# A multi-layer token network with attention, gated linear attention and MLP stages

A Trainium2 kernel in Tile, and a series of changes to it. Each change is traced through the code, then its result is given.

`Net` keeps 512 tokens in `xt` and their transposed activations as an F32R pair, `xh` and `xl`. Most projections stream weight chunks by DMA, split them into `wh` and `wl`, and let `mm3` accumulate three products per k block in PSUM banks, which ScalarE and VectorE then evacuate. In `layer_b` the decay goes through a 16-column projection into `al`, a second matmul with `wa` into `pz[h]`, and a scan into `b`; `ada` returns six pieces that fill rows of the DRAM tile `net.mod`. The framework derives all semaphores from the tile accesses, and the `bufs` count of each tag limits how many of its tiles are live.

## The kernel

This version passes the check below. Parts that the changes do not touch are left out, as marked.

~~~python
from contextlib import ExitStack, contextmanager
import numpy as np
import concourse.bass as bass
import concourse.tile as tile
from concourse import mybir
from concourse.masks import make_identity
from concourse._compat import with_exitstack
F32 = mybir.dt.float32
F32R = mybir.dt.float32r
I32 = mybir.dt.int32
AF = mybir.ActivationFunctionType
ALU = mybir.AluOpType
AX = mybir.AxisListType
PSUM = bass.MemoryType.PSUM
ORDER_A = "S2 V S3 V S1 Q0 Q0 B1 A00 B2 Q1 A01 A10 A20 B3 Q1 A30 A11 A21 X A31 O O O O".split()
ORDER_2 = [x.split() for x in ("VM VM AQ AQ KV KV W C",
                               "A1 A2 A3 C A0 C C OG OG",
                               "G M00 M01 F F M10 F M11 M20 M21 F F M30 F M31 F F")]
P = 128
S = 512
NT = S // P
D = 1024
KB = D // P
ALPHA = 4.0 ** 0.25
NEG = -1.0e30
TAKEN = -3.0e38
TWO_PI = 2.0 * np.pi
class Net:
    def __init__(self, ctx, tc, ins, out):
        self.tc, self.nc, self.ins, self.out = tc, tc.nc, ins, out
        nc = self.nc
        self.cp = ctx.enter_context(tc.tile_pool(name="cp", bufs=1))
        self.wp = ctx.enter_context(tc.tile_pool(name="wp", bufs=2))
        self.sp = ctx.enter_context(tc.tile_pool(name="sp", bufs=4))
        self.pp = ctx.enter_context(tc.tile_pool(name="pp", bufs=2, space=PSUM))
        self.new_xt()
        self.xh = self.cp.tile([P, KB, S], F32R, name="xT_hi")
        self.xl = self.cp.tile([P, KB, S], F32R, name="xT_lo")
        self.ident = self.cp.tile([P, P], F32, name="ident")
        make_identity(nc, self.ident)
        self.identr = self.cp.tile([P, P], F32R, name="identr")
# ... lines 42 to 44 left out
    def new_xt(self):
        self.xt = self.cp.tile([P, NT, D], F32, tag="xt", name="x_tok")
    @contextmanager
    def urgent(self):
        was = self.tc.cur_priority
        self.tc.cur_priority = start = -1000000 + self.nurgent
        yield
        self.nurgent += self.tc.cur_priority - start
        self.tc.cur_priority = was
    def const(self, val):
        if val not in self.epst:
            t = self.cp.tile([P, 1], F32, name=f"c{len(self.epst)}")
            self.nc.vector.memset(t, float(val))
            self.epst[val] = t
        return self.epst[val]
    def mm(self, ps, lt, rt, first, last):
        self.nc.tensor.matmul(ps, lt, rt, start=first, stop=last)
    def mm3(self, ps, lh, ll, rh, rl, first, last):
        self.mm(ps, lh, rh, first, False)
        self.mm(ps, lh, rl, False, False)
        self.mm(ps, ll, rh, False, last)
    def lo(self, out, x, hi, eng=None):
        (eng or self.nc.vector).tensor_tensor(out, x, hi.bitcast(F32), op=ALU.subtract)
    def hi(self, out, x):
        self.nc.scalar.activation(out, x, AF.Copy)
    def split(self, hi, lo, x):
        self.hi(hi, x)
        self.lo(lo, x, hi)
    def bank(self, tag="t", dt=F32):
        return self.pp.tile([P, 512], dt, tag=tag, bufs={"a": 3, "t": 2, "s": 2, "o": 1}[tag], name="ps_" + tag)
    def wraw(self, srcs, kb, n, name="w"):
        with self.urgent():
            raw = self.wp.tile([P, 2048], F32, tag="raw", name=name + "r")[:, : kb * n]
            rv = raw.rearrange("p (k n) -> p k n", k=kb)
            for psl, ap in srcs:
                self.nc.sync.dma_start(rv[psl], ap)
        return raw, rv
    def wsplit(self, raw, kb, n, name="w", pieces=2):
        with self.urgent():
            wh = self.wp.tile([P, 2048], F32R, tag="wh", name=name + "h")[:, : kb * n]
            wl = self.wp.tile([P, 2048], F32R, tag="wl", name=name + "l")[:, : kb * n]
            step = -(-kb // pieces)
            for i, k0 in enumerate(range(0, kb, step)):
                sl = slice(k0 * n, min(kb, k0 + step) * n)
                self.hi(wh[:, sl], raw[:, sl])
                self.lo(wl[:, sl], raw[:, sl], wh[:, sl], self.nc.gpsimd if i % 2 == 0 else self.nc.vector)
        return (wh.rearrange("p (k n) -> p k n", k=kb), wl.rearrange("p (k n) -> p k n", k=kb))
    def wchunk(self, w, r0, kb, c0, n):
        return self.wcols(w, r0, kb, [(c0, n)])
    def wcols(self, w, r0, kb, cols):
        n = sum(m for _, m in cols)
        with self.urgent():
            raw = self.wp.tile([P, 2048], F32, tag="raw", name="wr")[:, : kb * n]
# ... lines 98 to 103 left out
    def wchunk4(self, w, r0, c0):
        return self.wchunk(w, r0, 4, c0, 512)
    def wheads(self, w, r0, c0):
        raw, _ = self.wraw([(slice(64 * b, 64 * b + 64), w[r0 + b * 256 : r0 + b * 256 + 256, c0 : c0 + 512]
                             .rearrange("(r d) n -> d r n", d=64)) for b in range(2)], 4, 512)
        return self.wsplit(raw, 4, 512)
    def proj_tok(self, *args, **kw):
        for _ in self.proj_steps(*args, **kw):
            pass
    def proj_steps(self, ah, al, chunks, n, evac, tiles=range(NT), serial=False):
        tiles = list(tiles)
        nck = len(chunks)
# ... lines 116 to 132 left out
    def xk(self):
        return lambda k: self.xh[:, k, :], lambda k: self.xl[:, k, :]
    def wtok(self, w, *cols, r0=0):
        def mk(i):
            return lambda: (*self.wcols(w, r0 + i * 512, 4, cols), list(range(4 * i, 4 * i + 4)))
        return [mk(i) for i in range(2)]
    def proj_feat(self, w, c0, nblk, evac, late=False):
        xh, xl = self.xh, self.xl
        for b0 in range(0, nblk, 2):
            wh, wl = self.wchunk(w, 0, KB, c0 + b0 * P, 2 * P)
            ps = [self.bank("a") for _ in range(2)]
            parts = [slice(0, 3 * P), slice(3 * P, S)] if late and b0 == 0 else [slice(0, S)]
            for part in parts:
                for b in range(2):
                    sl = slice(b * P, (b + 1) * P)
                    for k in range(KB):
                        self.mm3(ps[b][:, part], wh[:, k, sl], wl[:, k, sl], xh[:, k, part], xl[:, k, part], k == 0, k == KB - 1)
                    if part is parts[-1]:
                        evac(b0 + b, ps[b])
    def transpose_half(self, src, oh, ol, t, half):
        ps = self.bank()
        for j in range(4):
            self.nc.tensor.transpose(ps[:, j * P : (j + 1) * P], src[:, j * P : (j + 1) * P], self.ident)
        pv = ps.rearrange("p (k n) -> p k n", k=4)
        sl = (slice(None), slice(4 * half, 4 * half + 4), slice(t * P, (t + 1) * P))
        self.split(oh[sl], ol[sl], pv)
    def bcast_row(self, dst, row):
        self.nc.sync.dma_start(dst, row.unsqueeze(0).to_broadcast([P, row.shape[0]]))
    def ln_stats(self, src, st, h):
        self.nc.vector.bn_stats(st[:, h, :], src[:, h * 512 : (h + 1) * 512])
    def ln_tile(self, src, st, t, g, b, parts=True):
        nc, sp = self.nc, self.sp
        mv = sp.tile([P, 2], F32, name="mv")
        nc.vector.bn_aggr(mv, st)
        sd = sp.tile([P, 1], F32, name="sd")
        nc.scalar.activation(sd, mv[:, 1:2], AF.Sqrt, bias=self.const(1e-5), scale=1.0)
        rs = sp.tile([P, 1], F32, name="rs")
# ... lines 170 to 177 left out
def rotary_tables(net, pool, positions, inv):
    nc = net.nc
    pi = pool.tile([NT, P], I32, name="pos_i")
    nc.scalar.dma_start(pi, positions[0].rearrange("(t p) -> t p", p=P))
    pr = pool.tile([NT, P], F32, name="pos_r")
# ... lines 183 to 185 left out
    pf = pool.tile([P, NT], F32, name="pos_f")
    nc.vector.tensor_copy(pf, pt[:, :NT])
    iv = pool.tile([P, 8], F32, name="inv")
    net.bcast_row(iv, inv)
    ang = pool.tile([P, NT, 8], F32, name="ang")
    nc.vector.tensor_tensor(ang, pf.unsqueeze(2).to_broadcast([P, NT, 8]),
                            iv.unsqueeze(1).to_broadcast([P, NT, 8]), op=ALU.mult)
    cc = pool.tile([P, NT, 16], F32, name="cc")
    ss = pool.tile([P, NT, 16], F32, name="ss")
# ... lines 195 to 199 left out
    for shift, dst, sgn in ((0.0, "s", 1.0), (0.25, "c", 1.0)):
        n = pool.tile([P, NT, 8], F32, name="n_" + dst)
# ... lines 202 to 204 left out
        r = pool.tile([P, NT, 8], F32, name="r_" + dst)
# ... lines 206 to 218 left out
def rotate(net, pool, src, H, t, cc, ss):
    nc = net.nc
    a = pool.tile([P, 8, 16], F32, name="rot_a")[:, :H, :]
    b = pool.tile([P, 8, 16], F32, name="rot_b")[:, :H, :]
    nc.vector.tensor_tensor(a, src[:, :, 0:16], cc[:, t, :].unsqueeze(1).to_broadcast([P, H, 16]), op=ALU.mult)
    nc.vector.tensor_tensor(b[:, :, 0:8], src[:, :, 8:16], ss[:, t, 0:8].unsqueeze(1).to_broadcast([P, H, 8]), op=ALU.mult)
    nc.vector.tensor_tensor(b[:, :, 8:16], src[:, :, 0:8], ss[:, t, 8:16].unsqueeze(1).to_broadcast([P, H, 8]), op=ALU.mult)
    nc.vector.tensor_tensor(a, a, b, op=ALU.add)
    return a
def split_rot(net, pool, src, rot, hi, lo, scale=None):
    nc = net.nc
    for sl, x in ((slice(16, 64), src[:, :, 16:64]), (slice(0, 16), rot)):
        if scale is None:
            net.split(hi[:, :, sl], lo[:, :, sl], x)
        else:
            nc.scalar.activation(hi[:, :, sl], x, AF.Copy, scale=scale)
            nc.vector.scalar_tensor_tensor(lo[:, :, sl], x, scale, hi[:, :, sl].bitcast(F32), op0=ALU.mult, op1=ALU.subtract)
def transpose_stack(net, st, n, dst_of):
    nc = net.nc
    for j0 in range(0, n, 4):
        m = min(4, n - j0)
        ps = net.bank("t", F32R)
        for j in range(m):
            nc.tensor.transpose(ps[:, j * P : (j + 1) * P], st[:, j0 + j, :], net.identr)
        v = ps[:, : m * P].bitcast(F32).rearrange("p (j n) -> p j n", j=m)
        nc.scalar.activation(dst_of(j0, m), v, AF.Copy)
def softmax_pv(net, pool, t, W, nkb, qT, kTh, kTl, v, g0, bias, oh, ol, kofs, pw=512, norm="aaaa"):
# ... lines 246 to 248 left out
    for gi in range(2):
        pt = pool.tile([P, NT, 4, P], F32, name="pt", bufs=2)
        for r in range(4):
# ... lines 252 to 255 left out
            mn = pool.tile([P, 1], F32, name="mn", bufs=4)
            pr = pool.tile([P, pw], F32, tag="prob", name="prob", bufs=4)[:, :W]
# ... lines 258 to 263 left out
            sm = pool.tile([P, 1], F32, name="sum", bufs=4)
            nc.scalar.activation(pr, src, AF.Exp, bias=mn, scale=-1.0, accum_out=sm)
            rc = pool.tile([P, 1], F32, name="rcp", bufs=4)
# ... lines 267 to 282 left out
def layer_a(net, first):
# ... lines 284 to 286 left out
    with tc.tile_pool(name="da", bufs=1) as da:
        caus = da.tile([P, P], F32, name="caus")
# ... lines 289 to 291 left out
        kTh = da.tile([P, 4, S], F32R, name="kTh")
        kTl = da.tile([P, 4, S], F32R, name="kTl")
        v = da.tile([P, NT, 4, 64], F32, name="v")
        qT = [net.cp.tile([P, 8, S], F32R, tag="xt", name="qT0"), da.tile([P, 8, S], F32R, name="qT1")]
        with tc.tile_pool(name="di", bufs=1) as di, tc.tile_pool(name="dr", bufs=2) as dr:
            cc, ss = rotary_tables(net, di, I["positions"], I["inv_a"])
            iq = da.tile([P, 8 * S], F32R, tag="iq", name="iq")
            iqT = iq[:, : 24 * P].rearrange("p (h n) -> p h n", h=8)
            ik = iq[:, 24 * P :].rearrange("p (a n) -> p a n", a=2)
            iws = di.tile([P, NT, 8], F32, name="iws")
            def ev_heads(dst, tofs, h0, scale):
                def f(t, ps):
                    v8 = ps.rearrange("p (h d) -> p h d", h=8)
                    rot = rotate(net, dr, v8, 8, t, cc, ss)
                    st = dr.tile([P, 10, 2, 64], F32R, tag="st", name="hst")[:, :8]
                    split_rot(net, dr, v8, rot, st[:, :, 0, :], st[:, :, 1, :], scale)
                    sv = st.rearrange("p h a d -> p h (a d)")
                    transpose_stack(net, sv, 8, lambda j0, m: dst[:, h0 + j0 : h0 + j0 + m, (t - tofs) * P : (t - tofs + 1) * P])
                return f
            net.proj_tok(*xk, [lambda: (*first, [0, 1, 2, 3]), net.wtok(w_in, (1536, 512))[1]], 512, ev_heads(iqT, 1, 0, None), tiles=range(1, NT))
            def ev_k(t, ps):
                nc.vector.tensor_scalar(iws[:, t, :], ps[:, 320:328], float(np.float32(8.0 ** -0.5)), None, op0=ALU.mult)
                k5 = ps[:, 0:320].rearrange("p (h d) -> p h d", h=5)
                rot = rotate(net, dr, k5, 5, t, cc, ss)
                st = dr.tile([P, 2, 5, 2, 64], F32R, tag="st", name="kst")
                split_rot(net, dr, k5, rot, st[:, 0, :, 0, :], st[:, 1, :, 0, :])
                nc.scalar.copy(st[:, 0, :, 1, :], st[:, 0, :, 0, :])
                nc.vector.tensor_copy(st[:, 1, :, 1, :], st[:, 1, :, 0, :])
                tsl = slice(t * P, (t + 1) * P)
                sv = st.rearrange("p a h b d -> p a h (b d)")
                transpose_stack(net, sv[:, :, 4, :], 2, lambda j0, m: ik[:, :, tsl])
                for a, dst in ((0, kTh), (1, kTl)):
                    transpose_stack(net, sv[:, a], 4, lambda j0, m: dst[:, j0 : j0 + m, tsl])
            net.proj_tok(*xk, net.wtok(w_in, (1024, 256), (2048, 72)), 328, ev_k)
            scs, bias = {}, {0: caus}
            def score(t):
                W = (t + 1) * P
                sc = scs[t] = di.tile([P, S], F32, name=f"sc{t}")[:, :W]
                for h in range(8):
# ... lines 331 to 334 left out
                    rl = di.tile([P, 576], F32, tag="prob", name="rl", bufs=4)[:, :W]
# ... lines 336 to 341 left out
            def best(t):
                sc = scs[t]
                for rnd in range(16):
                    m8 = dr.tile([P, 8], F32, name=f"m8_{t}")
                    nc.vector.max(m8, sc)
                    nc.vector.match_replace(sc, m8, sc, TAKEN)
                nc.vector.tensor_scalar(sc, sc, TAKEN, -NEG, op0=ALU.not_equal, op1=ALU.mult)
                bias[t] = sc
            def attend(t, gp):
                if gp == 0 and "oa" not in have:
                    have["oa"] = da.tile([P, 2, 4, S], F32R, tag="iq", name="oa")
                oh, ol = (have["oa"][:, 0], have["oa"][:, 1]) if gp == 0 else (net.xh, net.xl)
                softmax_pv(net, di, t, (t + 1) * P, t + 1, qT[gp], kTh, kTl, v, 2 * gp, bias[t], oh, ol, 4 * gp, 576, "dada")
            def reload():
                net.new_xt()
                for t in range(NT):
                    nc.sync.dma_start(net.xt[:, t, :], I["x"][0, t * P : (t + 1) * P, :])
# ... lines 359 to 374 left out
def load_ln(net, pool, g, b):
    gt = pool.tile([P, D], F32, name="ln_g")
    bt = pool.tile([P, D], F32, name="ln_b")
    net.bcast_row(gt, g)
    net.bcast_row(bt, b)
    return gt, bt
def out_part(net, w_o, ah, al):
    def ev(t, ps):
        net.nc.vector.scalar_tensor_tensor(net.xt[:, t, 0:512], net.xt[:, t, 0:512], ALPHA, ps, op0=ALU.mult, op1=ALU.add)
    return net.proj_steps(ah, al, [lambda: (*net.wheads(w_o, 0, 0), list(range(4)))], 512, ev, serial=True)
def out_ln(net, i, w_o, oa=None):
    nc, tc, I = net.nc, net.tc, net.ins
    with tc.tile_pool(name="ol", bufs=1) as op:
        g, b = load_ln(net, op, I["ln_mix_g"][i], I["ln_mix_b"][i])
        acc = op.tile([P, NT, D], F32, name="acc")
        st = op.tile([P, NT, 2, 6], F32, name="st")
        for c in range(2):
            def mk(gp):
                chunk = net.wchunk4 if oa is None else net.wheads
                return lambda: (*chunk(w_o, gp * 512, c * 512), list(range(4 * gp, 4 * gp + 4)))
            def ev(t, ps):
                sl = slice(c * 512, (c + 1) * 512)
                nc.vector.scalar_tensor_tensor(acc[:, t, sl], net.xt[:, t, sl], 1.0 if oa is not None and c == 0 else ALPHA, ps, op0=ALU.mult, op1=ALU.add)
                net.ln_stats(acc[:, t, :], st[:, t], c)
                if c == 1:
                    net.ln_tile(acc[:, t, :], st[:, t], t, g, b)
            xk = net.xk()
            if oa is not None:
                xk = [lambda k, i=i: oa[:, i, k, :] if k < 4 else net.xk()[i](k) for i in range(2)]
            net.proj_tok(*xk, [mk(1)] if oa is not None and c == 0 else [mk(0), mk(1)], 512, ev, serial=True)
def mlp(net, i, extra=None, parts=True, after=None):
    nc, tc, I = net.nc, net.tc, net.ins
    w_up, w_dn = I["mlp_w_up"][i], I["mlp_w_down"][i]
    with tc.tile_pool(name="ml", bufs=1) as mp:
        g, b = load_ln(net, mp, I["ln_mlp_g"][i], I["ln_mlp_b"][i])
        acc = mp.tile([P, NT, D], F32, name="acc")
        st = mp.tile([P, NT, 2, 6], F32, name="st")
        hh = mp.tile([P, 8, S], F32R, name="hh")
        hl = mp.tile([P, 8, S], F32R, name="hl")
        NC = 4
        for c in range(NC):
            def ev_up(j, ps):
                r = mp.tile([P, S], F32, name="relu", bufs=3)
                nc.scalar.activation(r, ps, AF.Relu)
                nc.vector.tensor_tensor(r, r, r, op=ALU.mult)
                net.split(hh[:, j, :], hl[:, j, :], r)
            net.proj_feat(w_up, c * 1024, 8, ev_up, late=c == 0)
            for n in range(2):
                sl = slice(n * 512, (n + 1) * 512)
                def ev(t, ps):
                    if c == 0:
                        nc.vector.scalar_tensor_tensor(acc[:, t, sl], net.xt[:, t, sl], ALPHA, ps, op0=ALU.mult, op1=ALU.add)
                    else:
                        nc.vector.tensor_tensor(acc[:, t, sl], acc[:, t, sl], ps, op=ALU.add)
                    if c == NC - 1:
                        net.ln_stats(acc[:, t, :], st[:, t], n)
                        if n == 1:
                            net.ln_tile(acc[:, t, :], st[:, t], t, g, b, parts)
                            if after is not None:
                                after(t)
                net.proj_tok(lambda k: hh[:, k, :], lambda k: hl[:, k, :], net.wtok(w_dn, (n * 512, 512), r0=c * 1024), 512, ev,
                             serial=c == NC - 1 and n == 1)
            if extra is not None and c < 3:
                for e in extra[2 * c : 2 * c + 2]:
                    e(mp)
def layer_b(net):
    nc, tc, I = net.nc, net.tc, net.ins
    w_in, w_o = I["b_w_in"][0], I["b_w_o"][0]
    xh, xl = net.xh, net.xl
    H, DV, C = 4, 256, P
    NCH = S // C
    with tc.tile_pool(name="gb", bufs=1) as gb, tc.tile_pool(name="gt", bufs=2) as gt:
        eye = gb.tile([P, P], I32, name="eye")
        nc.sync.dma_start(eye, I["eye"])
        masks = gb.tile([P, 7, C // 2], I32, name="masks")
        nc.sync.dma_start(masks, I["lvl"])
        b = gb.tile([P, H, S], F32, name="bcum")
        attn = gb.tile([P, H, S], F32, name="attnT")
        nc.gpsimd.memset(attn, 0.0)
        ones = gb.tile([P, C], F32, name="ones")
        nc.gpsimd.memset(ones, 1.0)
        gn = gb.tile([P, DV], F32, name="gn")
        net.bcast_row(gn, I["b_g_norm"][0])
        qT = gb.tile([P, H, S], F32, name="gqT")
        kT = gb.tile([P, H, S], F32, name="gkT")
        def ev_q(j, ps):
            nc.scalar.activation(qT[:, j, :], ps, AF.Copy, scale=float(np.float32(128.0 ** -0.5)))
        def ev_k(j, ps):
            nc.scalar.activation(kT[:, j, :], ps, AF.Copy)
        with net.urgent():
            wn = gb.tile([P, KB, 16], F32, name="wn")
            nc.gpsimd.dma_start(wn, w_in[:, 3072:3088].rearrange("(k p) n -> p k n", p=P))
            wnr = gb.tile([P, KB, 32], F32R, name="wnr")
            net.hi(wnr[:, :, 0:16], wn)
            net.lo(wnr[:, :, 16:32], wn, wnr[:, :, 0:16], nc.gpsimd)
        net.proj_feat(w_in, 0, 4, ev_q, late=True)
        wa = gt.tile([P, S], F32, tag="d", name="wa", bufs=3)
        for c in range(2):
            nc.sync.dma_start(wa[16 * c : 16 * c + 16, :], I["b_w_a2"][0])
        nc.sync.dma_start(wa[32:33, :], I["b_b_a"])
        al = gt.tile([P, S], F32, tag="x", name="al")
        nc.vector.memset(al[32:33, :], 1.0)
        ps = net.bank("a")
        for n, x in enumerate((xh, xl)):
            for k in range(KB):
                net.mm(ps[:32], wnr[:, k, :], x[:, k, :], n == 0 and k == 0, n == 1 and k == KB - 1)
        nc.vector.tensor_copy(al[:32], ps[:32])
        y = gb.tile([P, NT, D], F32, name="gy")
        e = y.rearrange("p t d -> p (t d)")[:, : H * S].rearrange("p (h s) -> p h s", h=H)
        pz = []
        for h in range(H):
            pz.append(net.bank("st"[h % 2]))
            nc.tensor.matmul(pz[h], wa[:33, h * P : (h + 1) * P], al[:33], start=True, stop=True)
            nc.scalar.activation(e[:, h], pz[h], AF.Abs)
        for f, kw in ((AF.Exp, dict(scale=-1.0)), (AF.Ln, dict(bias=net.const(1.0)))):
            for h in range(0, H, 2):
                nc.scalar.activation(e[:, h : h + 2], e[:, h : h + 2], f, **kw)
        for h in range(H):
            nc.vector.scalar_tensor_tensor(e[:, h], pz[h], 0.0, e[:, h], op0=ALU.min, op1=ALU.subtract)
            for c in range(NCH):
                sl = slice(c * C, (c + 1) * C)
                nc.vector.tensor_tensor_scan(b[:, h, sl], ones, e[:, h, sl], 0.0, op0=ALU.mult, op1=ALU.add)
        net.proj_feat(w_in, 512, 4, ev_k)
        for h in range(H):
            ps = net.bank("s")
            kq = gt.tile([P, S], F32, tag="x", name="kq")
            nc.gpsimd.tensor_tensor(kq, kT[:, h, :], qT[:, h, :], op=ALU.mult)
            for c in range(NCH):
                nc.tensor.matmul(ps[:, c : c + 1], kq[:, c * C : (c + 1) * C], ones[:, 0:1], start=True, stop=True)
            nc.vector.copy_predicated(attn[:, h, :].rearrange("p (c n) -> p c n", c=NCH), eye.unsqueeze(1).to_broadcast([P, NCH, C]),
                                      ps[:, :NCH].unsqueeze(2).to_broadcast([P, NCH, C]))
            for lv in range(7):
                hb = 64 >> lv
                nb = S // (2 * hb)
                v4 = lambda a: a.rearrange("p (n a b) -> p n a b", a=2, b=hb)
                bv = v4(b[:, h, :])
                ref = bv[:, :, 0, hb - 1 : hb].to_broadcast([P, nb, hb])
                d = gt.tile([P, S], F32, tag="d", name="d", bufs=3)
                x = gt.tile([P, S], F32, tag="x", name="x")
# ... lines 514 to 518 left out
                nc.vector.tensor_tensor(xv[:, :, 1, :], dv[:, :, 1, :], v4(qT[:, h, :])[:, :, 1, :], op=ALU.mult)
                ps = net.bank("s")
                m = nb // NCH
                for c in range(NCH):
                    nc.tensor.matmul(ps[:, c * 64 : c * 64 + 64], x[:, c * C : (c + 1) * C], xv[:, c * m : (c + 1) * m, 1, :], start=True, stop=True)
                fold = lambda a: a.rearrange("p (c n b) -> p c n b", c=NCH, b=hb)
                nc.vector.copy_predicated(
                    attn[:, h, :].rearrange("p (c n a b) -> p c n a b", c=NCH, a=2, b=hb)[:, :, :, 1, :],
                    masks[:, lv, :].rearrange("p (n b) -> p n b", b=hb).unsqueeze(1).to_broadcast([P, NCH, m, hb]),
                    fold(ps[:, : S // 2]))
        v = gb.tile([P, NT, D], F32, name="gv")
        ssq = gb.tile([P, NT, H], F32, name="ssq")
        for c in range(2):
            net.proj_tok(*net.xk(), net.wtok(w_in, (1024 + c * 512, 512)), 512,
                         lambda t, ps: nc.scalar.activation(v[:, t, c * 512 : (c + 1) * 512], ps, AF.Copy))
        st = [gb.tile([P, DV], F32, name=f"state{h}") for h in range(H)]
        def chunk(c):
            sl = slice(c * C, (c + 1) * C)
            if c > 0:
                qe = gt.tile([P, H, C], F32, tag="qe", name="qe")
                nc.scalar.activation(qe, b[:, :, sl], AF.Exp, scale=1.0 / 16.0)
                el = gt.tile([P, H], F32, name="el")
                nc.vector.tensor_copy(el, qe[:, :, C - 1])
                nc.vector.tensor_tensor(qe, qe, qT[:, :, sl], op=ALU.mult)
            if c < NCH - 1:
                kd = gt.tile([P, H, C], F32, tag="x", name="kd")
                last = b[:, :, (c + 1) * C - 1 : (c + 1) * C].to_broadcast([P, H, C])
                nc.vector.tensor_tensor(kd, last, b[:, :, sl], op=ALU.subtract)
                nc.scalar.activation(kd, kd, AF.Exp, scale=1.0 / 16.0)
                nc.vector.tensor_tensor(kd, kd, kT[:, :, sl], op=ALU.mult)
                pt = net.bank("t")
                for h in range(H):
                    nc.tensor.transpose(pt[:, h * P : (h + 1) * P], kd[:, h, :], net.ident)
                kdt = gt.tile([P, H, P], F32, name="kdt", bufs=1)
                nc.scalar.activation(kdt, pt.rearrange("p (h n) -> p h n", h=H), AF.Copy)
            for hp in range(2):
                ps = net.bank("s")
                for hh in range(2):
                    h = 2 * hp + hh
                    o = ps[:, hh * DV : (hh + 1) * DV]
                    vs = v[:, c, h * DV : (h + 1) * DV]
                    nc.tensor.matmul(o, attn[:, h, sl], vs, start=True, stop=c == 0)
                    if c > 0:
                        nc.tensor.matmul(o, qe[:, h, :], st[h], start=False, stop=True)
                yv = y[:, c, hp * 512 : (hp + 1) * 512]
                nc.vector.tensor_copy(yv, ps)
                sq = gt.tile([P, 512], F32, tag="sq", name="sq", bufs=1)
# ... lines 566 to 568 left out
            if c < NCH - 1:
                for hp in range(2):
                    ps = net.bank("o")
                    for hh in range(2):
                        h = 2 * hp + hh
                        o = ps[:, hh * DV : (hh + 1) * DV]
                        nc.tensor.matmul(o, kdt[:, h, :], v[:, c, h * DV : (h + 1) * DV], start=True, stop=True)
                        if c == 0:
                            nc.vector.tensor_copy(st[h], o)
                        else:
                            nc.vector.scalar_tensor_tensor(st[h], st[h], el[:, h : h + 1], o, op0=ALU.mult, op1=ALU.add)
        def gate(c, t, ps):
            sl = slice(c * 512, (c + 1) * 512)
            r = gt.tile([P, 512], F32, tag="r", name="r", bufs=3)
# ... lines 583 to 596 left out
        for c in range(2):
            net.proj_tok(*net.xk(), net.wtok(w_in, (2048 + c * 512, 512)), 512, lambda t, ps: gate(c, t, ps), serial=c == 1)
    out_ln(net, 1, w_o)
def ada(net):
# ... lines 601 to 603 left out
    def piece(cg, pool):
        if not have:
            cd = have["cd"] = pool.tile([P, KB], F32, name="cond")
            nc.sync.dma_start(cd, I["c_2"][0].rearrange("(k p) -> p k", p=P))
            nc.scalar.activation(cd, cd, AF.Silu)
            ones = have["ones"] = pool.tile([P, 32], F32, name="ones1")
            nc.vector.memset(ones, 1.0)
        cd, ones = have["cd"], have["ones"]
        acc = pool.tile([P, D], F32, name="mod_acc")
        for k in range(KB):
            raw = pool.tile([P, D], F32, name="mod_raw", bufs=3)
            nc.sync.dma_start(raw, w[k * P : (k + 1) * P, cg * D : (cg + 1) * D])
            if k == 0:
                nc.vector.tensor_scalar(acc, raw, cd[:, 0:1], None, op0=ALU.mult)
            else:
                nc.vector.scalar_tensor_tensor(acc, raw, cd[:, k : k + 1], acc, op0=ALU.mult, op1=ALU.add)
        def quarters(src):
            dst = pool.tile([P, 256], F32, name="mod_b", bufs=2)
            for n in range(4):
                nc.sync.dma_start(dst[32 * n : 32 * n + 32, :], src[:, n * 256 : (n + 1) * 256].to_broadcast([32, 256]))
            return dst
        row = pool.tile([P, 256], F32, name="mod_row")
        bia = quarters(I["b_ada_2"][0:1, cg * D : (cg + 1) * D])
        ps = net.bank("s")[:, :256]
        for n in range(4):
            net.mm(ps[32 * n : 32 * n + 32, :], ones, acc[:, n * 256 : (n + 1) * 256], True, True)
        nc.vector.tensor_tensor(row, ps, bia, op=ALU.add)
        if cg in (1, 4):
            g = quarters(I["norm_mix_g_2" if cg == 1 else "norm_ffn_g_2"][0:1, :])
            nc.vector.scalar_tensor_tensor(row, row, 1.0, g, op0=ALU.add, op1=ALU.mult)
        for n in range(4):
            nc.sync.dma_start(net.mod[cg : cg + 1, n * 256 : (n + 1) * 256], row[32 * n : 32 * n + 1, :])
    return [lambda pool, cg=cg: piece(cg, pool) for cg in range(6)]
def load_mod(net, pool, a, b):
    at = pool.tile([P, D], F32, name="mod_a")
    bt = pool.tile([P, D], F32, name="mod_s")
    net.bcast_row(at, net.mod[a])
    net.bcast_row(bt, net.mod[b])
    return at, bt
def rms_half(net, pool, sq, x, h):
    junk = pool.tile([P, 512], F32, tag="junk", name="junk", bufs=2)
    net.nc.scalar.activation(junk, x[:, h * 512 : (h + 1) * 512], AF.Square, accum_out=sq[:, h : h + 1])
def rms_rstd(net, sq):
    nc, sp = net.nc, net.sp
    sd = sp.tile([P, 1], F32, name="sd")
    nc.vector.tensor_tensor(sd, sq[:, 0:1], sq[:, 1:2], op=ALU.add)
    nc.scalar.activation(sd, sd, AF.Sqrt, bias=net.const(1e-6), scale=1.0 / D)
    rs = sp.tile([P, 1], F32, name="rs")
    nc.vector.reciprocal(rs, sd)
    return rs
def rms_mod(net, pool, t, a, b, sq=None):
    nc = net.nc
    if sq is None:
        sq = net.sp.tile([P, 2], F32, name="sq2")
# ... lines 658 to 660 left out
    hm = pool.tile([P, D], F32, name="hm", bufs=1)
    for h in range(2):
        sl = slice(h * 512, (h + 1) * 512)
        nc.vector.scalar_tensor_tensor(hm[:, sl], net.xt[:, t, sl], rs, a[:, sl], op0=ALU.mult, op1=ALU.mult)
        (nc.vector if h == 0 or t == NT - 1 else nc.gpsimd).tensor_tensor(hm[:, sl], hm[:, sl], b[:, sl], op=ALU.add)
        net.transpose_half(hm[:, sl], net.xh, net.xl, t, h)
def head_rms(net, pool, x, H, d, name, tag="hsq", bufs=2):
    nc = net.nc
    sq = pool.tile([P, 512], F32, tag=tag, name="hsq", bufs=bufs)[:, : H * d]
    nc.scalar.activation(sq, x, AF.Square)
    ss = pool.tile([P, H], F32, name="hss" + name)
    nc.vector.tensor_reduce(ss, sq.rearrange("p (h d) -> p h d", h=H), axis=AX.X, op=ALU.add)
    nc.scalar.activation(ss, ss, AF.Sqrt, bias=net.const(1e-6), scale=1.0 / d)
    nc.vector.reciprocal(ss, ss)
    return ss
def run_steps(order, flows, acts):
    for step in order:
        if step in flows:
            next(flows[step])
        else:
            acts[step[0]](*map(int, step[1:]))
def second(net):
    nc, tc, I = net.nc, net.tc, net.ins
    xh, xl = net.xh, net.xl
    w_in, w_out = I["w_in_2"][0], I["w_out_2"][0]
    H = 4
    xk = net.xk()
    with tc.tile_pool(name="sm", bufs=1) as sm:
        qk = sm.tile([P, 8, S], F32, name="mqk")
        v1 = sm.tile([P, NT, H, P + 2], F32, name="mv")
        nc.gpsimd.memset(v1, 1.0)
        og = sm.tile([P, NT, H * P], F32, name="mog")
        gates = sm.tile([P, NT, 16], F32, name="gtok")
        oah = sm.tile([P, 4, S], F32R, name="oah")
        oal = sm.tile([P, 4, S], F32R, name="oal")
        cw = sm.tile([P, 48], F32, name="cw")
        with tc.tile_pool(name="sa", bufs=1) as sa:
            qT = sa.tile([P, 8, S], F32R, name="aqT")
            kTh = sa.tile([P, 2, S], F32R, name="akTh")
            kTl = sa.tile([P, 2, S], F32R, name="akTl")
            v = sa.tile([P, NT, 2, 64], F32, name="av")
            def ev_conv(j, ps):
                y = qk[:, j, :]
                nc.scalar.activation(y, ps, AF.Identity, bias=cw[:, 40 + j : 41 + j], scale=cw[:, 16 + j : 17 + j])
                for k in (0, 1, 3, 4):
                    sh = k - 2
                    o = slice(max(0, -sh), S - max(0, sh))
                    i = slice(max(0, sh), S - max(0, -sh))
                    nc.vector.scalar_tensor_tensor(y[:, o], ps[:, i], cw[:, k * 8 + j : k * 8 + j + 1], y[:, o],
                                                   op0=ALU.mult, op1=ALU.add)
            def conv():
                for j in (0, 4, 2, 6):
                    net.proj_feat(w_in, 768 + j * P, 2, lambda b, ps: ev_conv(j + b, ps))
                    yield
            def conv_weights():
                pc = net.bank("t")
                nc.tensor.transpose(pc[:, :48], cw48, net.ident[:48, :48])
                nc.vector.tensor_copy(cw, pc[:, :48])
            flows = {"C": conv(), "OG": net.proj_steps(*xk, net.wtok(w_in, (2304, 512)), 512,
                                                        lambda t, ps: nc.scalar.activation(og[:, t, :], ps, AF.Copy))}
            with tc.tile_pool(name="sr", bufs=2) as sr:
                flows["VM"] = net.proj_steps(*xk, net.wtok(w_in, (1792, 512)), 512, lambda t, ps: nc.scalar.activation(
                    v1[:, t, :, 0:P], ps.rearrange("p (h d) -> p h d", h=H), AF.Copy))
                cw48 = sr.tile([48, P], F32, name="cw48", bufs=1)
                nc.sync.dma_start(cw48[0:40, :], I["conv_w_2"][0].rearrange("k (b p) -> (k b) p", p=P))
                nc.sync.dma_start(cw48[40:48, :], I["conv_b_2"][0].rearrange("(b p) -> b p", p=P))
                run_steps(ORDER_2[0][:1], flows, {})
                tabs = axial_tables(net, sr)
                gb = sr.tile([P, 16], F32, name="gate_b", bufs=1)
                net.bcast_row(gb, I["gate_b_2"][0])
                def rope(x, Hn, t, cg, sg):
# ... lines 732 to 734 left out
                    xn = v3(sr.tile([P, 512], F32, tag="xn", name="xn"))
                    bb = v3(sr.tile([P, 512], F32, tag="xb", name="xb", bufs=1))
# ... lines 737 to 746 left out
                def ev_q(t, ps):
                    xn = rope(ps, 8, t, tabs["cq"], tabs["sq"])
                    st = sr.tile([P, 8, 2, 64], F32R, tag="st", name="qst", bufs=1)
                    nc.scalar.activation(st[:, :, 0, :], xn, AF.Copy, scale=-0.125)
                    nc.vector.scalar_tensor_tensor(st[:, :, 1, :], xn, -0.125, st[:, :, 0, :].bitcast(F32), op0=ALU.mult, op1=ALU.subtract)
                    transpose_stack(net, st.rearrange("p h a d -> p h (a d)"), 8,
                                    lambda j0, m: qT[:, j0 : j0 + m, t * P : (t + 1) * P])
                flows["AQ"] = net.proj_steps(*xk, net.wtok(w_in, (0, 512)), 512, ev_q)
                def ev_kv(t, ps):
                    xn = rope(ps[:, 0:128], 2, t, tabs["ck"], tabs["sk"])
                    st = sr.tile([P, 2, 2, 2, 64], F32R, tag="st", name="kst", bufs=1)
# ... lines 758 to 769 left out
            with tc.tile_pool(name="sp2", bufs=1) as sp2:
                run_steps(ORDER_2[1], flows, {"A": lambda t: softmax_pv(net, sp2, t, S, NT, qT, kTh, kTl, v, 0, None, oah, oal, 0)})
        with tc.tile_pool(name="mo", bufs=1) as mo:
            g1 = mo.tile([P, D], F32, name="g1")
# ... lines 774 to 777 left out
            with tc.tile_pool(name="mo2", bufs=1) as mo2:
                mix_out(net, mo2, w_out, g1, a, b, oah, oal)
    ffn(net)
def axial_tables(net, pool):
    nc, I = net.nc, net.ins
    c = pool.tile([P, NT, 64], F32, name="axc", bufs=1)
    s = pool.tile([P, NT, 64], F32, name="axs", bufs=1)
# ... lines 785 to 787 left out
    for n, g in (("q", I["q_norm_g_2"]), ("k", I["k_norm_g_2"])):
        gt = pool.tile([P, 64], F32, name="g_" + n, bufs=1)
        net.bcast_row(gt, g[0])
        gs = pool.tile([P, 2, 2, 16], F32, name="gs_" + n, bufs=1)
# ... lines 792 to 794 left out
        for nm, tab, gg in (("c", c, gt), ("s", s, gs.rearrange("p a b d -> p (a b d)"))):
            o = pool.tile([P, NT, 64], F32, name="tab" + nm + n, bufs=1)
# ... lines 797 to 799 left out
def mlstm_prep(net, mb, gates):
    nc, tc, I = net.nc, net.tc, net.ins
    H = 4
    cm = mb.tile([P, 2, P], F32, name="cm")
    nc.sync.dma_start(cm, I["cmask"])
    em = mb.tile([P, 2, NT, H], F32, name="em")
    bd = mb.tile([P, 2, NT, H], F32, name="bd")
    bo = mb.tile([P, 2, NT, NT, H], F32, name="bo")
    rh = mb.tile([36, S], F32R, name="rowh")
    rl = mb.tile([36, S], F32R, name="rowl")
    with tc.tile_pool(name="mp", bufs=1) as mp:
        tri = mp.tile([P, 3, P], F32, name="tri")
        nc.sync.dma_start(tri, I["tri"])
        gv = gates.rearrange("p t (a b) -> p t a b", a=4)
        lf = mp.tile([P, NT, 2, H], F32, name="lf")
        li = mp.tile([P, NT, 2, H], F32, name="li")
        ab = mp.tile([P, NT, 2, H], F32, name="lab")
# ... lines 817 to 823 left out
        pft = mp.tile([P, 2, NT, H], F32, name="pft")
        ones = mp.tile([H, P], F32, name="ones4")
        nc.vector.memset(ones, 1.0)
        r = mp.tile([36, S], F32, name="rowr")
        nc.gpsimd.memset(r, 0.0)
        for d in range(2):
            rows = []
            for nm, src in (("f", lf), ("i", li)):
# ... lines 832 to 834 left out
                x = mp.tile([H, S], F32, tag=f"row{nm}", name=f"row{nm}{d}")
# ... lines 836 to 839 left out
            m = mp.tile([H, S], F32, tag="rowm", name=f"rowm{d}")
            nc.vector.tensor_tensor_scan(rv(m), rv(f), rv(i), 0.0, op0=ALU.add, op1=ALU.max)
            pf = mp.tile([H, S], F32, tag="rowp", name=f"rowp{d}")
# ... lines 843 to 858 left out
        sums = mp.tile([P, 3, NT, 2, H], F32, name="sums")
# ... lines 860 to 873 left out
def mlstm(net, qk, v1, og, prep, flows):
    nc, tc, I = net.nc, net.tc, net.ins
    H = 4
    cm, em, bd, bo, rh, rl = prep
    with tc.tile_pool(name="mb", bufs=1) as mb, tc.tile_pool(name="mt", bufs=2) as mt:
        for j in range(8):
            nc.scalar.activation(qk[:, j, :], qk[:, j, :], AF.Silu)
        gt = mb.tile([P, H * P], F32, name="mng")
        net.bcast_row(gt, I["mlstm_norm_g_2"][0])
        def gate():
            for t in range(NT):
                nc.scalar.activation(og[:, t, :], og[:, t, :], AF.Sigmoid)
                nc.gpsimd.tensor_tensor(og[:, t, :], og[:, t, :], gt, op=ALU.mult)
        hacc = mb.tile([P, NT, H, P], F32, name="hacc")
        ssq = mb.tile([P, NT, H], F32, name="ssq")
        ksc = float(np.float32(128.0 ** -0.5))
        have = {}
        def head(h, d):
            if d == 0:
                ss = have[h] = []
                for a in range(NT):
                    ps = net.bank("s")
                    nc.tensor.matmul(ps, qk[:, 4 + h, a * P : (a + 1) * P], qk[:, h, :], start=True, stop=True)
                    s = mt.tile([P, S], F32, name="ssb", bufs=5)
# ... lines 898 to 904 left out
            rm = mt.tile([P, NT, P], F32, name="rm")
# ... lines 906 to 908 left out
            den = mt.tile([P, NT], F32, name="den")
            ws = []
            for a in range(NT):
                bs = list(range(a, NT)) if d == 0 else list(range(0, a + 1))
                w = mt.tile([P, S], F32, name="wexp", bufs=4)
# ... lines 914 to 940 left out
            sq = mt.tile([P, NT, P], F32, tag="rm", name="hsq")
# ... lines 942 to 951 left out
def mix_part(net, mo, w_out, g1, oah, oal):
    nc = net.nc
    for c in range(2):
        def ev(t, ps):
            sl = slice(c * 512, (c + 1) * 512)
            tmp = mo.tile([P, 512], F32, name="mtmp", bufs=2)
            nc.vector.tensor_tensor(tmp, ps, g1[:, sl], op=ALU.mult)
            nc.gpsimd.tensor_tensor(net.xt[:, t, sl], net.xt[:, t, sl], tmp, op=ALU.add)
        yield from net.proj_steps(lambda k: oah[:, k, :], lambda k: oal[:, k, :],
                                  [lambda: (*net.wheads(w_out, 0, c * 512), list(range(4)))], 512, ev, serial=True)
def mix_out(net, mo, w_out, g1, a, b, oah, oal):
    nc = net.nc
    sq = mo.tile([P, NT, 2], F32, name="msq")
    def ev(c, t, ps):
        sl = slice(c * 512, (c + 1) * 512)
        tmp = mo.tile([P, 512], F32, name="mtmp", bufs=2)
        nc.vector.tensor_tensor(tmp, ps, g1[:, sl], op=ALU.mult)
        nc.vector.tensor_tensor(net.xt[:, t, sl], net.xt[:, t, sl], tmp, op=ALU.add)
        rms_half(net, mo, sq[:, t, :], net.xt[:, t, :], c)
        if c == 1:
            rms_mod(net, mo, t, a, b, sq[:, t, :])
# ... lines 973 to 977 left out
def ffn(net):
    nc, tc, I = net.nc, net.tc, net.ins
    wg, wu, wd = I["w_gate_2"][0], I["w_up_2"][0], I["w_down_2"][0]
    with tc.tile_pool(name="ff", bufs=1) as fp:
        g2 = fp.tile([P, D], F32, name="g2")
        gf = fp.tile([P, D], F32, name="gf")
        net.bcast_row(g2, net.mod[5])
        net.bcast_row(gf, I["final_norm_g_2"])
        acc = fp.tile([P, NT, D], F32, name="acc")
        hh = fp.tile([P, 8, S], F32R, name="hh")
        hl = fp.tile([P, 8, S], F32R, name="hl")
        sq = fp.tile([P, NT, 2], F32, name="fsq")
        groups = [(0, 8), (8, 8), (16, 6)]
        for gi, (b0, nb) in enumerate(groups):
            for j0 in range(0, nb, 2):
                sg = {}
                def ev_g(j, ps):
                    s = fp.tile([P, S], F32, name="silu", bufs=3)
                    nc.scalar.activation(s, ps, AF.Silu)
                    sg[j] = s
                def ev_u(j, ps):
                    s = sg[j]
                    nc.vector.tensor_tensor(s, s, ps, op=ALU.mult)
                    net.split(hh[:, j0 + j, :], hl[:, j0 + j, :], s)
# ... lines 1002 to 1006 left out
                def chunk(k0, kb):
                    return lambda: (*net.wchunk(wd, (b0 + k0) * P, kb, n * 512, 512), list(range(k0, k0 + kb)))
# ... lines 1009 to 1032 left out
def load_x(net, src, w=None):
# ... lines 1034 to 1036 left out
    with net.urgent():
        if w is not None:
            raw = net.wp.tile([P, 2048], F32, tag="raw", name="wr")
# ... lines 1040 to 1051 left out
    return first if w is not None else None
def store_x(net, dst):
    for t in range(NT):
        net.nc.sync.dma_start(dst[t * P : (t + 1) * P, :], net.xt[:, t, :])
# ... lines 1056 to 1081 left out
STAGES = ["ln1", "mlp1", "ln2", "mlp2", "out"]
@with_exitstack
def tile_net(ctx: ExitStack, tc: tile.TileContext, ins, out, first=0, last=4):
    net = Net(ctx, tc, ins, out)
    dp = ctx.enter_context(tc.tile_pool(name="dr_mod", bufs=1, space=bass.MemoryType.DRAM))
    net.mod = dp.tile([6, D], F32, name="mod")
    fw = load_x(net, ins["x"][0], ins["a_w_in"][0][0:512, 1536:2048] if first == 0 else None)
    if first == 4:
        with tc.tile_pool(name="ada", bufs=1) as ap:
# ... lines 1091 to 1095 left out
    for s in range(first, last + 1):
# ... lines 1097 to 1104 left out
        elif s == 3:
            with tc.tile_pool(name="s0", bufs=1) as s0:
# ... lines 1107 to 1112 left out
_INS = ['x', 'positions', 'a_w_in', 'a_w_o', 'b_w_in', 'b_w_a2', 'b_b_a', 'b_g_norm', 'b_w_o', 'ln_mix_g', 'ln_mix_b',
# ... lines 1114 to 1116 left out
def kernel(**inputs):
# ... lines 1118 to 1123 left out
    for name, a in data.items():
        arrays[f"in_{name}_dram"] = a
        args[name] = nc.dram_tensor(f"in_{name}_dram", a.shape, mybir.dt.from_np(a.dtype), kind="ExternalInput").ap()
    out = nc.dram_tensor("out_0_dram", (1, S, D), F32, kind="ExternalOutput").ap()
# ... lines 1128 to 1132 left out
~~~

## The check

Each version is built for the chip and then run in the instruction-level simulator with its race detector on. The run must end, and the outputs must be finite and agree with the reference within bounds. A version can fail by a data race (a PSUM bank conflict among them), a semaphore race, a deadlock, NaN or inf, wrong values, a read of memory that it has not written, or a refusal by the build. The simulator fills memory that was never written with NaN and refuses most reads of bytes that still belong to an earlier tile. Tile gives a tile its slot at its first write; tiles of one tag take their slots in the order in which the code first writes them, while other ready work may be reordered; a deadlock over slots is found when the kernel is built.

## Change 1, to the kernel above

~~~diff
--- before.py
+++ after.py
@@ -484,7 +484,7 @@
         pz = []
         for h in range(H):
             pz.append(net.bank("st"[h % 2]))
-            nc.tensor.matmul(pz[h], wa[:33, h * P : (h + 1) * P], al[:33], start=True, stop=True)
+            nc.tensor.matmul(pz[h], wa[:, h * P : (h + 1) * P], al, start=True, stop=True)
             nc.scalar.activation(e[:, h], pz[h], AF.Abs)
         for f, kw in ((AF.Exp, dict(scale=-1.0)), (AF.Ln, dict(bias=net.const(1.0)))):
             for h in range(0, H, 2):
~~~

The change makes the four matmuls into `pz[h]` contract over all 128 partitions of `wa` and `al` instead of the first 33. Two things are to be checked: whether every row of `wa` and `al` that the matmul reads has been written by these tiles' own instructions, and whether the rows past the first 33 add exactly zero to `pz[h]`.

`wa` is a [128, 512] tile, the first of tag "d" in pool `gt`. Three DMAs write it: rows 0 to 15 and 16 to 31 come from `I["b_w_a2"][0]`, and row 32 comes from `nc.sync.dma_start(wa[32:33, :], I["b_b_a"])`. The new operand `wa[:, h * P : (h + 1) * P]` covers 128 rows, so 95 of them, rows 33 to 127, have no writer in this tile. Taking a slot clears nothing. The matmul for h = 0 therefore reads memory that `wa` never wrote, which the check forbids whether an earlier tile or nothing filled those bytes.

`al` is written in rows 0 to 31 by `nc.vector.tensor_copy(al[:32], ps[:32])` and in row 32 by its memset of 1.0. No line zeroes the rest of either tile, so rows 33 to 127 do not add zero. The unwritten rows of `al` are a second fault in the same matmul; `wa` is the stationary operand, loaded before `al` streams past it, so its read is met first. On a chip the leftover products would be summed into `pz[h]`.

Verdict: it reads memory that it has not written, or goes out of bounds.

Result: the version read memory that it had not written, or went out of bounds.

~~~text
RuntimeError: Attempt to read data for sbuf tensor wa_5556 (id: 715) accessed memory that's potentially conflicting with
  - mod_raw_4728 (line 614, id: 652)
~~~

## Change 2, to the kernel above

~~~diff
--- before.py
+++ after.py
@@ -484,7 +484,7 @@
         pz = []
         for h in range(H):
             pz.append(net.bank("st"[h % 2]))
-            nc.tensor.matmul(pz[h], wa[:33, h * P : (h + 1) * P], al[:33], start=True, stop=True)
+            nc.tensor.matmul(pz[h], wa[:, h * P : (h + 1) * P], al, start=True, stop=True)
             nc.scalar.activation(e[:, h], pz[h], AF.Abs)
         for f, kw in ((AF.Exp, dict(scale=-1.0)), (AF.Ln, dict(bias=net.const(1.0)))):
             for h in range(0, H, 2):
@@ -617,22 +617,22 @@
                 nc.vector.tensor_scalar(acc, raw, cd[:, 0:1], None, op0=ALU.mult)
             else:
                 nc.vector.scalar_tensor_tensor(acc, raw, cd[:, k : k + 1], acc, op0=ALU.mult, op1=ALU.add)
-        def quarters(src):
-            dst = pool.tile([P, 256], F32, name="mod_b", bufs=2)
-            for n in range(4):
-                nc.sync.dma_start(dst[32 * n : 32 * n + 32, :], src[:, n * 256 : (n + 1) * 256].to_broadcast([32, 256]))
-            return dst
-        row = pool.tile([P, 256], F32, name="mod_row")
-        bia = quarters(I["b_ada_2"][0:1, cg * D : (cg + 1) * D])
-        ps = net.bank("s")[:, :256]
-        for n in range(4):
-            net.mm(ps[32 * n : 32 * n + 32, :], ones, acc[:, n * 256 : (n + 1) * 256], True, True)
-        nc.vector.tensor_tensor(row, ps, bia, op=ALU.add)
+        halves = lambda src: [src[:, n * 512 : (n + 1) * 512].to_broadcast([32, 512]) for n in range(2)]
+        row = pool.tile([64, 512], F32, name="mod_row")
+        bia = pool.tile([64, 512], F32, name="mod_b")
+        for n, src in enumerate(halves(I["b_ada_2"][0:1, cg * D : (cg + 1) * D])):
+            nc.sync.dma_start(bia[32 * n : 32 * n + 32, :], src)
+        ps = net.bank("s")
+        for n in range(2):
+            net.mm(ps[32 * n : 32 * n + 32, :], ones, acc[:, n * 512 : (n + 1) * 512], True, True)
+        nc.vector.tensor_tensor(row, ps[:64], bia, op=ALU.add)
         if cg in (1, 4):
-            g = quarters(I["norm_mix_g_2" if cg == 1 else "norm_ffn_g_2"][0:1, :])
+            g = pool.tile([64, 512], F32, tag="mod_b", name="mod_g")
+            for n, src in enumerate(halves(I["norm_mix_g_2" if cg == 1 else "norm_ffn_g_2"][0:1, :])):
+                nc.sync.dma_start(g[32 * n : 32 * n + 32, :], src)
             nc.vector.scalar_tensor_tensor(row, row, 1.0, g, op0=ALU.add, op1=ALU.mult)
-        for n in range(4):
-            nc.sync.dma_start(net.mod[cg : cg + 1, n * 256 : (n + 1) * 256], row[32 * n : 32 * n + 1, :])
+        for n in range(2):
+            nc.sync.dma_start(net.mod[cg : cg + 1, n * 512 : (n + 1) * 512], row[32 * n : 32 * n + 1, :])
     return [lambda pool, cg=cg: piece(cg, pool) for cg in range(6)]
 def load_mod(net, pool, a, b):
     at = pool.tile([P, D], F32, name="mod_a")
~~~

The change widens the `pz[h]` matmuls to all partitions of `wa` and `al`, and has `ada` build its rows from two 512-column halves instead of four quarters. Two things are to be checked: whether all 128 rows of `wa` and `al` are written before those matmuls, and whether `g` takes the single `mod_b` slot only after the add has read `bia`.

The writers of `wa` are still three DMAs: `wa[16 * c : 16 * c + 16, :]` for c = 0 and 1 fills rows 0 to 31, and `wa[32:33, :]` fills row 32. `al` still gets rows 0 to 31 from the copy of `ps[:32]` and row 32 from a memset. The matmul now reads `wa[:, h * P : (h + 1) * P]` and `al`, 128 rows each, so rows 33 to 127 of both are read without a write. The stationary operand `wa` is loaded before `al` streams, so at h = 0 the read of `wa` breaks the check first; the same gap in `al` stands behind it.

`bia` takes the `mod_b` slot at its two DMAs. Its only reader is `nc.vector.tensor_tensor(row, ps[:64], bia, op=ALU.add)`, which needs `ps` and `bia` but not `g`. The two DMAs into `g` come later in the code and wait for the release after that add, so no circle forms and this place is in order. The rows without a writer, those of `wa` first, decide the change.

Verdict: it reads memory that it has not written, or goes out of bounds.

Result: the version read memory that it had not written, or went out of bounds.

~~~text
RuntimeError: Attempt to read data for sbuf tensor wa_5516 (id: 715) accessed memory that's potentially conflicting with
  - mod_raw_4694 (line 614, id: 652)
~~~

## Change 3, to the kernel above

~~~diff
--- before.py
+++ after.py
@@ -462,29 +462,29 @@
         def ev_k(j, ps):
             nc.scalar.activation(kT[:, j, :], ps, AF.Copy)
         with net.urgent():
-            wn = gb.tile([P, KB, 16], F32, name="wn")
-            nc.gpsimd.dma_start(wn, w_in[:, 3072:3088].rearrange("(k p) n -> p k n", p=P))
-            wnr = gb.tile([P, KB, 32], F32R, name="wnr")
-            net.hi(wnr[:, :, 0:16], wn)
-            net.lo(wnr[:, :, 16:32], wn, wnr[:, :, 0:16], nc.gpsimd)
+            wn = gb.tile([P, KB, 32], F32, name="wn")
+            nc.gpsimd.memset(wn, 0.0)
+            nc.gpsimd.dma_start(wn[:, :, 16:32], w_in[:, 3072:3088].rearrange("(k p) n -> p k n", p=P))
         net.proj_feat(w_in, 0, 4, ev_q, late=True)
         wa = gt.tile([P, S], F32, tag="d", name="wa", bufs=3)
-        for c in range(2):
-            nc.sync.dma_start(wa[16 * c : 16 * c + 16, :], I["b_w_a2"][0])
-        nc.sync.dma_start(wa[32:33, :], I["b_b_a"])
+        nc.gpsimd.memset(wa, 0.0)
+        for c in range(4):
+            nc.sync.dma_start(wa[32 * c + 16 : 32 * c + 32, :], I["b_w_a2"][0])
+        nc.sync.dma_start(wa[0:1, :], I["b_b_a"])
         al = gt.tile([P, S], F32, tag="x", name="al")
-        nc.vector.memset(al[32:33, :], 1.0)
         ps = net.bank("a")
         for n, x in enumerate((xh, xl)):
-            for k in range(KB):
-                net.mm(ps[:32], wnr[:, k, :], x[:, k, :], n == 0 and k == 0, n == 1 and k == KB - 1)
-        nc.vector.tensor_copy(al[:32], ps[:32])
+            for i in range(2):
+                for c in range(4):
+                    net.mm(ps[32 * c : 32 * c + 32], wn[:, 2 * c + i, :], x[:, 2 * c + i, :].bitcast(F32), n == 0 and i == 0, n == 1 and i == 1)
+        nc.vector.tensor_copy(al, ps)
+        nc.vector.memset(al[0:1, :], 1.0)
         y = gb.tile([P, NT, D], F32, name="gy")
         e = y.rearrange("p t d -> p (t d)")[:, : H * S].rearrange("p (h s) -> p h s", h=H)
         pz = []
         for h in range(H):
             pz.append(net.bank("st"[h % 2]))
-            nc.tensor.matmul(pz[h], wa[:33, h * P : (h + 1) * P], al[:33], start=True, stop=True)
+            nc.tensor.matmul(pz[h], wa[:, h * P : (h + 1) * P], al, start=True, stop=True)
             nc.scalar.activation(e[:, h], pz[h], AF.Abs)
         for f, kw in ((AF.Exp, dict(scale=-1.0)), (AF.Ln, dict(bias=net.const(1.0)))):
             for h in range(0, H, 2):
@@ -617,22 +617,22 @@
                 nc.vector.tensor_scalar(acc, raw, cd[:, 0:1], None, op0=ALU.mult)
             else:
                 nc.vector.scalar_tensor_tensor(acc, raw, cd[:, k : k + 1], acc, op0=ALU.mult, op1=ALU.add)
-        def quarters(src):
-            dst = pool.tile([P, 256], F32, name="mod_b", bufs=2)
-            for n in range(4):
-                nc.sync.dma_start(dst[32 * n : 32 * n + 32, :], src[:, n * 256 : (n + 1) * 256].to_broadcast([32, 256]))
-            return dst
-        row = pool.tile([P, 256], F32, name="mod_row")
-        bia = quarters(I["b_ada_2"][0:1, cg * D : (cg + 1) * D])
-        ps = net.bank("s")[:, :256]
-        for n in range(4):
-            net.mm(ps[32 * n : 32 * n + 32, :], ones, acc[:, n * 256 : (n + 1) * 256], True, True)
-        nc.vector.tensor_tensor(row, ps, bia, op=ALU.add)
+        halves = lambda src: [src[:, n * 512 : (n + 1) * 512].to_broadcast([32, 512]) for n in range(2)]
+        row = pool.tile([64, 512], F32, name="mod_row")
+        bia = pool.tile([64, 512], F32, name="mod_b")
+        for n, src in enumerate(halves(I["b_ada_2"][0:1, cg * D : (cg + 1) * D])):
+            nc.sync.dma_start(bia[32 * n : 32 * n + 32, :], src)
+        ps = net.bank("s")
+        for n in range(2):
+            net.mm(ps[32 * n : 32 * n + 32, :], ones, acc[:, n * 512 : (n + 1) * 512], True, True)
+        nc.vector.tensor_tensor(row, ps[:64], bia, op=ALU.add)
         if cg in (1, 4):
-            g = quarters(I["norm_mix_g_2" if cg == 1 else "norm_ffn_g_2"][0:1, :])
+            g = pool.tile([64, 512], F32, tag="mod_b", name="mod_g")
+            for n, src in enumerate(halves(I["norm_mix_g_2" if cg == 1 else "norm_ffn_g_2"][0:1, :])):
+                nc.sync.dma_start(g[32 * n : 32 * n + 32, :], src)
             nc.vector.scalar_tensor_tensor(row, row, 1.0, g, op0=ALU.add, op1=ALU.mult)
-        for n in range(4):
-            nc.sync.dma_start(net.mod[cg : cg + 1, n * 256 : (n + 1) * 256], row[32 * n : 32 * n + 1, :])
+        for n in range(2):
+            nc.sync.dma_start(net.mod[cg : cg + 1, n * 512 : (n + 1) * 512], row[32 * n : 32 * n + 1, :])
     return [lambda pool, cg=cg: piece(cg, pool) for cg in range(6)]
 def load_mod(net, pool, a, b):
     at = pool.tile([P, D], F32, name="mod_a")
~~~

The change accumulates the decay projection in four 32-partition groups of `ps`, contracts all rows of `wa` and `al`, and has `ada` work in halves. Two things are to be checked: whether each group of `ps` starts once and sums its two k blocks over `xh` and `xl`, and whether every row of `wa` and `al` is written, with unused rows contributing zero.

Group c of `ps` is rows 32c to 32c + 31. The flags `n == 0 and i == 0` and `n == 1 and i == 1` give each group four matmuls: one start, two plain, one stop. They cover blocks 2c and 2c + 1 over `xh` and then `xl`, 16 matmuls in all. The other groups start in the same bank, but the Trainium skill's page "PSUM — Partial Sum Buffer" says a start clears only the 32-partition quadrants it writes, so every sum survives.

`nc.gpsimd.memset(wa, 0.0)` writes 128 rows of `wa`; four DMAs then place `b_w_a2` in rows 32c + 16 to 32c + 31, and one puts `b_b_a` in row 0. The overlap of memset and DMA is ordered as a write after write. `nc.vector.tensor_copy(al, ps)` fills 128 rows of `al`, and row 0 then becomes 1.0. Columns 0 to 15 of `wn` are zero, so the unused rows are zero on both sides.

In `ada`, `g` enters `mod_b` after the add has read `bia`, and rows 0 and 32 of `row` supply both 512-column halves.

Verdict: it passes the check.

Result: the version passed the check.

## Change 4, on top of change 3

~~~diff
--- before.py
+++ after.py
@@ -484,7 +484,7 @@
         pz = []
         for h in range(H):
             pz.append(net.bank("st"[h % 2]))
-            nc.tensor.matmul(pz[h], wa[:, h * P : (h + 1) * P], al, start=True, stop=True)
+            nc.tensor.matmul(pz[h], wa[:33, h * P : (h + 1) * P], al[:33], start=True, stop=True)
             nc.scalar.activation(e[:, h], pz[h], AF.Abs)
         for f, kw in ((AF.Exp, dict(scale=-1.0)), (AF.Ln, dict(bias=net.const(1.0)))):
             for h in range(0, H, 2):
~~~

The change limits the matmuls into `pz[h]` to the first 33 rows of `wa` and `al`, where all 128 were contracted before. Two things are to be checked: whether rows 0 to 32 of `al` carry the partial sums of all eight k blocks, and whether the `b_b_a` row of `wa` and the matching row of ones in `al` lie within that range.

In the version it starts from, group c of `ps` occupies rows 32c to 32c + 31 and sums k blocks 2c and 2c + 1. The DMA `wn[:, :, 16:32]` leaves columns 0 to 15 of `wn` zero, so a group's data sit in rows 32c + 16 to 32c + 31: rows 16 to 31, 48 to 63, 80 to 95 and 112 to 127 of `al`. The slice `al[:33]` keeps only the first of these ranges, plus row 32, which is a zero row of group 1. Blocks 0 and 1 are contracted and blocks 2 to 7 are dropped, six of eight, for all four heads.

`nc.sync.dma_start(wa[0:1, :], I["b_b_a"])` and `nc.vector.memset(al[0:1, :], 1.0)` both use row 0, so the bias stays within the slice and is added once. All 33 rows read are written, and nothing stalls or turns to NaN. `pz[h]` holds the bias and a quarter of the blocks; `e`, the scan into `b` and every exponential of `b` take that wrong decay into the output.

Verdict: it gives wrong values.

Result: the version gave wrong values.

~~~text
output 0 (1, 512, 1024): relative error 5.021e-01 (under 2e-2 is asked for); farthest at (0, 262, 130): 143.91921997070312 for -39.88169479370117
~~~

## Change 5, on top of change 3

~~~diff
--- before.py
+++ after.py
@@ -462,29 +462,29 @@
         def ev_k(j, ps):
             nc.scalar.activation(kT[:, j, :], ps, AF.Copy)
         with net.urgent():
-            wn = gb.tile([P, KB, 32], F32, name="wn")
-            nc.gpsimd.memset(wn, 0.0)
-            nc.gpsimd.dma_start(wn[:, :, 16:32], w_in[:, 3072:3088].rearrange("(k p) n -> p k n", p=P))
+            wn = gb.tile([P, KB, 16], F32, name="wn")
+            nc.gpsimd.dma_start(wn, w_in[:, 3072:3088].rearrange("(k p) n -> p k n", p=P))
+            wnr = gb.tile([P, KB, 32], F32R, name="wnr")
+            net.hi(wnr[:, :, 0:16], wn)
+            net.lo(wnr[:, :, 16:32], wn, wnr[:, :, 0:16], nc.gpsimd)
         net.proj_feat(w_in, 0, 4, ev_q, late=True)
         wa = gt.tile([P, S], F32, tag="d", name="wa", bufs=3)
-        nc.gpsimd.memset(wa, 0.0)
-        for c in range(4):
-            nc.sync.dma_start(wa[32 * c + 16 : 32 * c + 32, :], I["b_w_a2"][0])
-        nc.sync.dma_start(wa[0:1, :], I["b_b_a"])
+        for c in range(2):
+            nc.sync.dma_start(wa[16 * c : 16 * c + 16, :], I["b_w_a2"][0])
+        nc.sync.dma_start(wa[32:33, :], I["b_b_a"])
         al = gt.tile([P, S], F32, tag="x", name="al")
+        nc.vector.memset(al[32:33, :], 1.0)
         ps = net.bank("a")
         for n, x in enumerate((xh, xl)):
-            for i in range(2):
-                for c in range(4):
-                    net.mm(ps[32 * c : 32 * c + 32], wn[:, 2 * c + i, :], x[:, 2 * c + i, :].bitcast(F32), n == 0 and i == 0, n == 1 and i == 1)
-        nc.vector.tensor_copy(al, ps)
-        nc.vector.memset(al[0:1, :], 1.0)
+            for k in range(KB):
+                net.mm(ps[:32], wnr[:, k, :], x[:, k, :], n == 0 and k == 0, n == 1 and k == KB - 1)
+        nc.vector.tensor_copy(al[:32], ps[:32])
         y = gb.tile([P, NT, D], F32, name="gy")
         e = y.rearrange("p t d -> p (t d)")[:, : H * S].rearrange("p (h s) -> p h s", h=H)
         pz = []
         for h in range(H):
             pz.append(net.bank("st"[h % 2]))
-            nc.tensor.matmul(pz[h], wa[:, h * P : (h + 1) * P], al, start=True, stop=True)
+            nc.tensor.matmul(pz[h], wa[:33, h * P : (h + 1) * P], al[:33], start=True, stop=True)
             nc.scalar.activation(e[:, h], pz[h], AF.Abs)
         for f, kw in ((AF.Exp, dict(scale=-1.0)), (AF.Ln, dict(bias=net.const(1.0)))):
             for h in range(0, H, 2):
~~~

The change returns the decay projection to one 32-row accumulation with split weights in `wnr` and a 33-row contraction, and leaves `ada` working in halves. Two things are to be checked: whether rows 0 to 32 of `wa` and `al` are all written and hold every term, and whether `g` enters the single `mod_b` slot only after `bia` has been read.

`net.hi` writes columns 0 to 15 of `wnr` and `net.lo` columns 16 to 31. The 16 matmuls into `ps[:32]` start once, at n = 0 and k = 0, and run all eight k blocks over `xh` and then `xl`. Rows 0 to 15 of `al` hold the product with the high part and rows 16 to 31 the product with the low part. Both ranges of `wa` hold `b_w_a2`, so the contraction adds the two parts. Row 32 pairs `b_b_a` with the 1.0 of `nc.vector.memset(al[32:33, :], 1.0)`. Rows 0 to 32 of both tiles are thus written, and the slices `[:33]` read nothing beyond them.

`bia` holds the single `mod_b` slot from its first DMA. `nc.vector.tensor_tensor(row, ps[:64], bia, op=ALU.add)` is its only reader and needs only `ps` and `bia`. The DMAs into `g` come after it in the code and wait for the release that this add allows. The add never waits on `g`, so the slot passes on without a circle, and `g` is read only by the following multiply.

Verdict: it passes the check.

Result: the version passed the check.

## Change 6, to the kernel above

~~~diff
--- before.py
+++ after.py
@@ -462,29 +462,29 @@
         def ev_k(j, ps):
             nc.scalar.activation(kT[:, j, :], ps, AF.Copy)
         with net.urgent():
-            wn = gb.tile([P, KB, 16], F32, name="wn")
-            nc.gpsimd.dma_start(wn, w_in[:, 3072:3088].rearrange("(k p) n -> p k n", p=P))
-            wnr = gb.tile([P, KB, 32], F32R, name="wnr")
-            net.hi(wnr[:, :, 0:16], wn)
-            net.lo(wnr[:, :, 16:32], wn, wnr[:, :, 0:16], nc.gpsimd)
+            wn = gb.tile([P, KB, 32], F32, name="wn")
+            nc.gpsimd.memset(wn, 0.0)
+            nc.gpsimd.dma_start(wn[:, :, 16:32], w_in[:, 3072:3088].rearrange("(k p) n -> p k n", p=P))
         net.proj_feat(w_in, 0, 4, ev_q, late=True)
         wa = gt.tile([P, S], F32, tag="d", name="wa", bufs=3)
-        for c in range(2):
-            nc.sync.dma_start(wa[16 * c : 16 * c + 16, :], I["b_w_a2"][0])
-        nc.sync.dma_start(wa[32:33, :], I["b_b_a"])
+        nc.gpsimd.memset(wa, 0.0)
+        for c in range(4):
+            nc.sync.dma_start(wa[32 * c + 16 : 32 * c + 32, :], I["b_w_a2"][0])
+        nc.sync.dma_start(wa[0:1, :], I["b_b_a"])
         al = gt.tile([P, S], F32, tag="x", name="al")
-        nc.vector.memset(al[32:33, :], 1.0)
         ps = net.bank("a")
         for n, x in enumerate((xh, xl)):
-            for k in range(KB):
-                net.mm(ps[:32], wnr[:, k, :], x[:, k, :], n == 0 and k == 0, n == 1 and k == KB - 1)
-        nc.vector.tensor_copy(al[:32], ps[:32])
+            for i in range(2):
+                for c in range(4):
+                    net.mm(ps[32 * c : 32 * c + 32], wn[:, 2 * c + i, :], x[:, 2 * c + i, :].bitcast(F32), n == 0 and i == 0, n == 1 and i == 1)
+        nc.vector.tensor_copy(al, ps)
+        nc.vector.memset(al[0:1, :], 1.0)
         y = gb.tile([P, NT, D], F32, name="gy")
         e = y.rearrange("p t d -> p (t d)")[:, : H * S].rearrange("p (h s) -> p h s", h=H)
         pz = []
         for h in range(H):
             pz.append(net.bank("st"[h % 2]))
-            nc.tensor.matmul(pz[h], wa[:33, h * P : (h + 1) * P], al[:33], start=True, stop=True)
+            nc.tensor.matmul(pz[h], wa[:, h * P : (h + 1) * P], al, start=True, stop=True)
             nc.scalar.activation(e[:, h], pz[h], AF.Abs)
         for f, kw in ((AF.Exp, dict(scale=-1.0)), (AF.Ln, dict(bias=net.const(1.0)))):
             for h in range(0, H, 2):
~~~

The change spreads the decay projection over four 32-partition groups of `ps` with zero-padded `wn`, and contracts all 128 rows of `wa` and `al`. Two things are to be checked: whether each group of `ps` starts once and keeps its sum while the other groups start, and whether every row of `wa` and `al` is written and pairs `b_w_a2`, `b_b_a` or zero with the right row.

`net.mm(ps[32 * c : 32 * c + 32], ...)` runs 16 times: for each n and i, c goes 0 to 3. Group c starts at n = 0, i = 0 and adds three more matmuls, so blocks 2c and 2c + 1 meet both `xh` and `xl`. All four starts hit one bank, on partitions 0, 32, 64 and 96. The Trainium skill's page "PSUM — Partial Sum Buffer" calls groups in different quadrants of one bank independent, so no start disturbs another group's sum.

`wa` is zeroed over 128 rows by `nc.gpsimd.memset(wa, 0.0)`; the later DMAs overlap it and are ordered behind it. They put the 16 rows of `b_w_a2` at 16, 48, 80 and 112, and `b_b_a` at row 0. `al` receives all of `ps`, whose 128 rows the groups wrote, and then 1.0 in row 0. Columns 16 to 31 of `wn` carry the weights, so each partial sum meets its `b_w_a2` row. The remaining rows are zero in both tiles. The 128-row contraction adds the four groups and the bias once.

Verdict: it passes the check.

Result: the version passed the check.
